# A change to a kernel

A Trainium2 kernel in raw Bass. Each change is traced through the code before it is run; then its result is given, and at the end why.

## The inputs

From the reference program:

~~~python
D_MODEL = 1024
BATCH = 1
SEQ = 1024
DEPTH = 1
HEAD = 64
RMS_EPS = 1e-6
A_WIDTH = D_MODEL
A_HEADS = A_WIDTH // HEAD
DECAY_LORA = 64
ICL_LORA = 64
GATE_LORA = 128
VRES_LORA = 32
A_COLS = 3 * A_WIDTH + DECAY_LORA + ICL_LORA + GATE_LORA
A_SPLITS = (A_WIDTH, 2 * A_WIDTH, 3 * A_WIDTH, 3 * A_WIDTH + DECAY_LORA, 3 * A_WIDTH + DECAY_LORA + ICL_LORA)
GN_EPS = 64e-5
DILATION_GROUPS = ((128, 1), (512, 4), (2048, 16))
B_HEADS_PER_GROUP = 4
B_HEADS = B_HEADS_PER_GROUP * len(DILATION_GROUPS)
B_WIDTH = B_HEADS * HEAD
B_OUT = B_HEADS_PER_GROUP * HEAD
B_COLS = 3 * B_WIDTH
DIL_BLOCK = 128
ROPE_THETA = 10000.0
C_WIDTH = D_MODEL
C_GROUPS = 8
C_CHUNK = 128
C_COLS = 2 * C_WIDTH
LN_EPS = 1e-5
N_BRANCHES = 3
GATE_COLS = N_BRANCHES * D_MODEL
IN_COLS = A_COLS + B_COLS + C_COLS + GATE_COLS
IN_SPLITS = (A_COLS, A_COLS + B_COLS, A_COLS + B_COLS + C_COLS)
N_GROUPS = 4
EXPERTS_PER_GROUP = 8
N_EXPERTS = N_GROUPS * EXPERTS_PER_GROUP
TOP_K = 2
~~~

The reference program's inputs, by name, type and shape:

~~~text
x: float32 [1, 1024, 1024]
norm_mix: float32 [1, 1024]
w_in: float32 [1, 1024, 10752]
mu_a: float32 [1, 3328]
w_decay0: float32 [1, 1024]
w_decay2: float32 [1, 64, 1024]
a0: float32 [1, 1024]
a2: float32 [1, 64, 1024]
g2: float32 [1, 128, 1024]
k_k: float32 [1, 1024]
k_a: float32 [1, 1024]
r_k: float32 [1, 16, 64]
lnx_w: float32 [1, 1024]
lnx_b: float32 [1, 1024]
vres_mu: float32 [0, 32]
vres_w1: float32 [0, 1024, 32]
vres_w2: float32 [0, 32, 1024]
vres_b: float32 [0, 1024]
sgu_ln_w: float32 [1, 1024]
sgu_ln_b: float32 [1, 1024]
sgu_ws: float32 [1, 8, 128, 128]
sgu_bs: float32 [1, 8, 128]
gate_b: float32 [1, 3, 1024]
w_pa: float32 [1, 1024, 1024]
w_pb: float32 [1, 256, 1024]
w_pc: float32 [1, 1024, 1024]
w_out: float32 [1, 1024, 1024]
norm_ffn: float32 [1, 1024]
router_grp: float32 [1, 1024, 4]
router_grp_b: float32 [1, 4]
router_exp: float32 [1, 1024, 32]
router_exp_b: float32 [1, 32]
moe_w1: float32 [1, 32, 1024, 512]
moe_w3: float32 [1, 32, 1024, 512]
moe_w2: float32 [1, 32, 512, 1024]
norm_final: float32 [1024]
~~~

## The kernel

This version passes the check below. Parts that the changes do not touch are left out, as marked.

~~~python
from contextlib import ExitStack
import concourse.bass as bass
from concourse import mybir
import numpy as np
F32 = mybir.dt.float32
I32 = mybir.dt.int32
U32 = mybir.dt.uint32
ALU = mybir.AluOpType
ACT = mybir.ActivationFunctionType
AX = mybir.AxisListType
ds = bass.ds
P = 128
T = 1024
D = 1024
KT = D // P
NT = T // P
HALF = 512
HEAD = 64
A_WIDTH = D
PAIRS = A_WIDTH // P
# ... lines 21 to 39 left out
B_OUT = B_GROUP_HEADS * HEAD
# ... lines 41 to 47 left out
RMS_EPS = 1e-6
# ... lines 49 to 53 left out
N_EXPERTS = N_GROUPS * PER_GROUP
FF = D // 2
# ... lines 56 to 61 left out
UNITS = WHOLE + (SMALL + 1) // 2
TOP_HALF = 2 * WHOLE + SMALL
MAX_EXTRA = 24
LIST_STEPS = 7
EXTRA_RUN = 4
RING = 10
# ... lines 68 to 72 left out
def unit_order():
# ... lines 74 to 78 left out
    middle = (len(halves) + 1) // 2
# ... lines 80 to 139 left out
class Steps:
    def __init__(self, sem, names, lead):
        self.sem, self.names, self.lead, self.seen = sem, names, lead, 0
    def start(self, engine):
        engine.sem_inc(self.sem, self.lead * len(self.names))
    def mark(self, name):
        assert self.names[self.seen % len(self.names)] == name, (name, self.names[self.seen % len(self.names)])
        self.seen += 1
        return self.sem
    def after(self, name, i=0):
        return (i + self.lead) * len(self.names) + self.names.index(name) + 1
class Kit:
    def __init__(self, nc, tag, ctx, cleared_later=None):
        self.nc, self.tag, self.ctx, self.cleared_later = nc, tag, ctx, cleared_later
    def sb(self, name, shape, dt=F32):
        return self.ctx.enter_context(self.nc.sbuf_tensor(f"{self.tag}_{name}", shape, dt))
    def ps(self, name, shape, dt=F32):
        return self.ctx.enter_context(self.nc.psum_tensor(f"{self.tag}_{name}", shape, dt))
    def sem(self, name):
        if self.cleared_later is not None:
            self.cleared_later.append(self.nc.alloc_semaphore(f"{self.tag}_{name}"))
            return self.cleared_later[-1]
        return self.ctx.enter_context(self.nc.semaphore(f"{self.tag}_{name}"))
    def steps(self, name, names, lead=1):
        return Steps(self.sem(name), names, lead)
def weight_columns(w, col, n):
    return w[:, ds(col, n)].rearrange("(k p) n -> p k n", p=P)
def norm_block(nc, k, x, table_rows, ident_d, hT, table, ident, xt, diag, junk, stat, warm, blank, rows, pp, next_loads, next_clears, next_products):
    x_in = [k.sem(f"x_in{t}") for t in range(NT)]
# ... lines 169 to 175 left out
    mean, rstd, scaled, moved = (k.sem(f"norm_{n}") for n in ("mean", "rstd", "scaled", "hT"))
    turned = k.sem("norm_turned")
    prow = pp[:, 4, 0:N_ROWS]
    def bank2(b):
        return pp[:, b:b + 2, :].rearrange("p a n -> p (a n)")
# ... lines 181 to 260 left out
def phase_rwkv(nc, x, table_rows, w_in, w_decay2, a2, g2, cd, hT, table, ident, ya_d, z_channel, z_token, blocks_g, blocks_t, blocks_n, w0, w0_in):
    marks = []
    with ExitStack() as ctx:
# ... lines 264 to 301 left out
        pp = k.ps("pp", [P, 8, HALF])
# ... lines 303 to 335 left out
        def bank2(b):
            return pp[:, b:b + 2, :].rearrange("p a n -> p (a n)")
# ... lines 338 to 409 left out
        xt = [flat[:, t * D:(t + 1) * D] for t in range(NT - 1)]
# ... lines 411 to 473 left out
        def _(pe):
# ... lines 475 to 593 left out
            def turn(p, j):
                if j == 0:
                    pe.wait_ge(PV["Kh"], p + 1)
                    pe.wait_ge(PV["Bh"], p + 1)
                    pe.wait_ge(PV["vadd"], p + 1)
                    if p:
                        pe.wait_ge(PV["Sf"], NCH * p)
                if j == 1:
                    pe.wait_ge(side_out, first_unit(p))
                if j >= 2:
                    pe.wait_ge(PA["TT"], 8 * p + j - 1)
                for a, x in enumerate((at, Kh, v, Bh)):
                    mm = pe.transpose(pp[:, turn_bank(j), a * P:(a + 1) * P], x[:, j * P:(j + 1) * P], ident[:, :])
                mm.then_inc(PM["turn"], 1)
# ... lines 608 to 923 left out
        def _(dve):
# ... lines 925 to 984 left out
                dve.tensor_tensor(kx[:, :], kx[:, :], pinv[:, :], ALU.mult).then_inc(PV["kt"], 1)
# ... lines 986 to 1025 left out
            def invert(p):
# ... lines 1027 to 1030 left out
                for i in range(1, GRID):
                    left = tb[:, 0:i, 0:i].rearrange("p s q -> p q s")
                    right = gb[:, 0:i, i:i + 1].rearrange("p s o -> p o s").to_broadcast([P, i, i])
# ... lines 1034 to 1084 left out
                dve.tensor_tensor(Tt[:, ms, :], Tt[:, ms, :], units(1), ALU.add).then_inc(PV["T4"], 1)
# ... lines 1086 to 1173 left out
def phase_qkv(nc, w_in, w_pc, w0, w0_in, z_u, z_v, ws, bs, ln_w, ln_b, cd, hT, ident, QK, VS, yC, y_extra, rows):
    with ExitStack() as ctx:
# ... lines 1176 to 1185 left out
        st = [k.sb(f"st{u}", [P, 2, 6]) for u in range(2)]
        ag = [k.sb(f"ag{u}", [P, 2]) for u in range(2)]
        rs = [k.sb(f"rs{u}", [P, 1]) for u in range(2)]
        pp = k.ps("pp", [P, 8, HALF])
# ... lines 1190 to 1196 left out
        proj = k.sem("proj")
# ... lines 1198 to 1210 left out
        V = {n: k.sem(f"dve_{n}") for n in ("sin", "cos", "rot", "stats", "mean", "eps", "rstd", "norm", "w", "b", "bias", "out")}
        block = ctx.enter_context(nc.Block())
        def bank2(b):
            return pp[:, b:b + 2, :].rearrange("p a n -> p (a n)")
# ... lines 1215 to 1423 left out
    for group, first, count, windows, blk in SEGMENTS:
        tiles += [(group, first + i, windows, blk) for i in range(max(count, 1))]
    return tiles
def phase_attend(nc, cd, scratch, z_gate, w_pc, ya_d, QK, VS, ident, table, yA, yB, yC, mT, w_pa, w_pb, wp0, wp0_in, w0_in):
    with ExitStack() as ctx:
# ... lines 1429 to 1446 left out
        pp = k.ps("pp", [P, 8, HALF])
# ... lines 1448 to 1460 left out
        V = {n: k.sem(f"dve_{n}") for n in ("mask", "max", "m", "neg", "rden", "O")}
# ... lines 1462 to 1493 left out
        def _(sp):
# ... lines 1495 to 1503 left out
            for r in range(ROUNDS):
# ... lines 1505 to 1509 left out
                if 2 <= r < 6:
                    part = slice(2 * (r - 2), 2 * (r - 1))
# ... lines 1512 to 1588 left out
        def _(act):
            def queries(r):
                for u, n, group, j, windows, blk in pair(r):
# ... lines 1592 to 1594 left out
                    act.activation(q[u][:, :, :], src.rearrange("p a r l -> p a (r l)"), ACT.Copy).then_inc(A["q"], 1)
            def gate(kt):
                act.wait_ge(gate_in[kt // 4], 16)
                act.activation(mT[:, kt, :], mT[:, kt, :], ACT.Sigmoid, bias=table[:, gate_c + kt:gate_c + kt + 1]).then_inc(gate_ok, 1)
            queries(0)
            for r in range(ROUNDS):
# ... lines 1601 to 1610 left out
                for u, n, group, j, windows, blk in pair(r):
                    act.wait_ge(PT, n + 1)
                    act.activation(by_bank(sm[u][:, :, 0:windows * P]), scores_of(u, windows), ACT.Copy).then_inc(A["PT"], 1)
# ... lines 1614 to 1619 left out
            act.activation(yB[:, :, :].rearrange("p c t -> p (c t)"), pp[:, 0:4, :].rearrange("p b n -> p (b n)"),
                           ACT.Copy).then_inc(CA, 1)
        @block.vector
        def _(dve):
# ... lines 1624 to 1630 left out
            for r in range(ROUNDS):
# ... lines 1632 to 1656 left out
                for u, n, group, j, windows, blk in pair(r):
                    dve.wait_ge(A["e"], H * n + H)
                    dve.reciprocal(mx[u][:, 2, :], ob[u][:, B_OUT + H:B_OUT + 2 * H]).then_inc(V["rden"], 1)
# ... lines 1660 to 1666 left out
            def link(ins):
                step[0] += 1
                ins.then_inc(CV, 1)
# ... lines 1670 to 1697 left out
def phase_merge(nc, z_gates, w_pa, w_pb, yA, yB, table, mT, w_out, wo, wo_in, wp0, wp0_in, spare):
    with ExitStack() as ctx:
        k = Kit(nc, "merge", ctx)
        Q = KT // 2
        HK = KT // 2
        zg = [k.sb(f"zg{u}", [P, 2, T]) for u in range(2)]
        wp = [wp0] + [k.sb(f"wp{u}", [P, KT + 2, P]) for u in range(1, 4)]
        T1, T2, T3, T4 = (spare[:, i // 2, (i % 2) * HK * HALF:(i % 2 + 1) * HK * HALF].rearrange("p (k n) -> p k n", k=HK) for i in range(4))
        Ss = [[spare[:, 2, (4 * u + i) * HALF:(4 * u + i + 1) * HALF].rearrange("p (k n) -> p k n", k=HK) for i in range(4)] for u in range(2)]
        m1, e1, e3 = ([spare[:, 3, (2 * i + u) * HALF:(2 * i + u + 1) * HALF] for u in range(2)] for i in range(3))
        pr = [spare[:, 3, (6 + b) * HALF:(7 + b) * HALF] for b in range(2)]
        pp = k.ps("pp", [P, 8, HALF])
# ... lines 1710 to 1713 left out
        m1_s = k.sem("m1_copied")
        V = k.sem("dve")
        block = ctx.enter_context(nc.Block())
        gate_b = ROWS["gate_b"][0]
        marks = {}
        def product(q, name):
            return len(MERGE_ORDER) * q + MERGE_ORDER.index(name) + 1
        def bank(q, name):
            return pp[:, (product(q, name) - 1) % 8, :]
        def corner(kt, lower):
            return wp[kt % 4][:, HK * lower:HK * lower + HK, :]
        def columns(h):
            return slice(h * HALF, (h + 1) * HALF)
        B11, B12, B21, B22 = (yA[:, HK * lower:HK * lower + HK, columns(h)] for lower in range(2) for h in range(2))
        @block.vector
        def _(dve):
            count = [0]
            def op(ins, name):
                count[0] += 1
                marks[name] = count[0]
                ins.then_inc(V, 1)
            def after(name):
                dve.wait_ge(V, marks[name])
            def weight_sums(q):
                a, b = 2 * q, 2 * q + 1
                s1, s2, s3, s4 = Ss[q % 2]
                dve.wait_ge(w_s[a % 4], 32 * (a // 4) + 32)
                dve.wait_ge(w_s[b % 4], 32 * (b // 4) + 32)
                if q >= 2:
                    dve.wait_ge(mm_done, product(q - 2, "M7"))
# ... lines 1744 to 1756 left out
            def gated_bank(bank, kt, h, b, name):
                dve.wait_ge(gates, 2 * kt + b + 1)
                if ("pr", b) in marks:
                    dve.wait_ge(V, marks["pr", b])
# ... lines 1761 to 1763 left out
                if (kt, h) in marks:
                    dve.wait_ge(V, marks[kt, h])
# ... lines 1766 to 1768 left out
            op(dve.tensor_tensor(T1, B12, B11, ALU.subtract), "T1")
            weight_sums(0)
            after("T1")
            op(dve.tensor_tensor(T2, B22, T1, ALU.subtract), "T2")
            op(dve.tensor_tensor(T3, B22, B12, ALU.subtract), "T3")
            after("T2")
            op(dve.tensor_tensor(T4, B21, T2, ALU.subtract), "T4")
            for q in range(Q):
                u, a, b = q % 2, 2 * q, 2 * q + 1
                dve.wait_ge(m1_s, q + 1)
                dve.wait_ge(mm_done, product(q, "M2"))
                if q >= 2:
                    after(f"addC21{q - 2}")
                op(dve.tensor_tensor(e3[u], m1[u], bank(q, "M2"), ALU.add), f"C11{q}")
                after(f"C11{q}")
                gated(e3[u], a, 0, 0, f"C11{q}")
                dve.wait_ge(mm_done, product(q, "M6"))
                if q >= 2:
                    after(f"addC12{q - 2}")
                op(dve.tensor_tensor(e1[u], m1[u], bank(q, "M6"), ALU.add), f"E1{q}")
                if q + 1 < Q:
                    weight_sums(q + 1)
                dve.wait_ge(mm_done, product(q, "M7"))
                after(f"E1{q}")
                after(f"addC11{q}")
                op(dve.tensor_tensor(e3[u], e1[u], bank(q, "M7"), ALU.add), f"E2{q}")
                after(f"E2{q}")
                op(dve.tensor_tensor(e1[u], e1[u], bank(q, "M5"), ALU.add), f"F{q}")
                op(dve.tensor_tensor(m1[u], e3[u], bank(q, "M5"), ALU.add), f"C22{q}")
                after(f"F{q}")
                op(dve.tensor_tensor(e1[u], e1[u], bank(q, "M3"), ALU.add), f"C12{q}")
# ... lines 1800 to 1803 left out
                for n in range(2):
                    dve.wait_ge(mm_done, product(q, f"PB{n}"))
                    gated_bank(bank(q, f"PB{n}"), a, n, 1, f"PB{n}{q}")
                dve.wait_ge(mm_done, product(q, "M4"))
                op(dve.tensor_tensor(e3[u], e3[u], bank(q, "M4"), ALU.add), f"C21{q}")
                after(f"C21{q}")
                gated(e3[u], b, 0, 0, f"C21{q}")
                for n in range(2, 4):
                    dve.wait_ge(mm_done, product(q, f"PB{n}"))
                    gated_bank(bank(q, f"PB{n}"), b, n - 2, 1, f"PB{n}{q}")
        @block.sync
        def _(sp):
            def weights(q):
                for kt in (2 * q, 2 * q + 1):
                    u = kt % 4
                    if q >= 2:
                        sp.wait_ge(mm_done, product(q - 2, "PB3"))
# ... lines 1821 to 1823 left out
            def gates_in(q):
                for u in range(2):
                    if q:
                        sp.wait_ge(V, marks[f"multPB{2 * u + 1}{q - 1}"])
# ... lines 1828 to 1832 left out
            sp.dma_start(wo, w_out.rearrange("(k p) n -> p k n", p=P)).then_inc(wo_in, 16)
# ... lines 1834 to 1837 left out
            sp.wait_ge(wo_in, 16)
        @block.tensor
        def _(pe):
            def claim(q, name):
                n = product(q, name) - 1 - 8
                if n >= 0:
                    pe.wait_ge(V, marks[LAST_READ[MERGE_ORDER[n % len(MERGE_ORDER)]] + str(n // len(MERGE_ORDER))])
                return bank(q, name)
            def multiply(q, name, left, right):
                out = claim(q, name)
                for c in range(HK):
                    mm = pe.matmul(out, left[:, c, :], right[:, c, :], start=c == 0, stop=c == HK - 1)
                mm.then_inc(mm_done, 1)
# ... lines 1851 to 1856 left out
            for q in range(Q):
                a, b = 2 * q, 2 * q + 1
                s1, s2, s3, s4 = Ss[q % 2]
                pe.wait_ge(w_s[a % 4], 32 * (a // 4) + 32)
                multiply(q, "M1", corner(a, 0), B11)
                pe.wait_ge(V, marks[f"S1{q}"])
                pe.wait_ge(V, marks["T1"])
                multiply(q, "M5", s1, T1)
                multiply(q, "M2", corner(a, 1), B21)
                pe.wait_ge(V, marks[f"S2{q}"])
                pe.wait_ge(V, marks["T2"])
                multiply(q, "M6", s2, T2)
                pe.wait_ge(V, marks[f"S4{q}"])
                multiply(q, "M3", s4, B22)
                pe.wait_ge(V, marks["T3"])
                multiply(q, "M7", s3, T3)
                branch_b(q, 0)
                branch_b(q, 1)
                pe.wait_ge(V, marks["T4"])
                pe.wait_ge(w_s[b % 4], 32 * (b // 4) + 32)
                multiply(q, "M4", corner(b, 1), T4)
# ... lines 1878 to 1880 left out
        def _(act):
# ... lines 1882 to 1885 left out
                    act.activation(zg[kt % 2][:, b, :], zg[kt % 2][:, b, :], ACT.Sigmoid, bias=table[:, col:col + 1]).then_inc(gates, 1)
            for q in range(Q):
                act.wait_ge(mm_done, product(q, "M1"))
                if q >= 2:
                    act.wait_ge(V, marks[f"addC22{q - 2}"])
# ... lines 1891 to 1898 stand in the diff
        wr = k.sb("wr", [P, KT, 40])
        rb = k.sb("rb", [P, 40])
        xt = [free[:, u, :] for u in range(2)]
        h2 = [free[:, 2 + u, :] for u in range(2)]
        hb = [free[:, 4 + u, :].rearrange("p (k n) -> p k n", k=KT) for u in range(2)]
        hot = free[:, 4:6, :].rearrange("p a n -> p (a n)").rearrange("p (j t n) -> p j t n", j=2, t=NT)
        junk = free[:, 6, :]
        ramp = free[:, 8, 0:2 * NT * (NB + 1)].rearrange("p (j t b) -> p j t b", j=2, t=NT)
        st = [k.sb(f"st{u}", [P, 4]) for u in range(2)]
        cst = {name: moe["lists"][name] if name in moe["lists"] else k.sb(name, [P, n]) for name, n in ROUTE_TABLES.items()}
        LG = k.sb("LG", [P, NT, 40])
# ... lines 1910 to 1927 left out
        over = moe["over"]
# ... lines 1929 to 1936 left out
        pp = k.ps("pp", [P, 8, HALF])
        x_in = [k.sem(f"x_in{u}") for u in range(2)]
# ... lines 1939 to 1942 left out
        proj = k.sem("proj")
        turned = k.sem("turned")
        logits = k.sem("logits")
        counted = k.sem("counted")
        ranked = k.sem("ranked")
        placed = k.sem("placed")
# ... lines 1949 to 1955 stand in the diff
        pos = pp[:, 7, 0:NT * N_EXPERTS].rearrange("p (t e) -> p t e", t=NT)
        tot = pp[:, 0, 0:N_EXPERTS]
# ... lines 1958 to 1970 stand in the diff
                marks[name] = step[0]
                ins.then_inc(C, 1)
                dve.wait_ge(C, step[0])
            def choose(t):
                if t == 0:
                    dve.wait_ge(in_s, 16 * (5 + tables))
                link(dve.max(g8[:, t, :], LG[:, t, 0:8]))
                link(dve.max_index(gi[:, t, :], g8[:, t, :], LG[:, t, 0:8]))
# ... lines 1979 to 1981 left out
                link(dve.tensor_tensor(em[:, t, :].rearrange("p (g e) -> p g e", g=4),
                                       LG[:, t, 8:40].rearrange("p (g e) -> p g e", g=4),
                                       wide(goh[:, t, :].unsqueeze(2), [P, 4, 8]), ALU.add))
                link(dve.max(e8[:, t, :], em[:, t, :]))
                link(dve.max_index(ei[:, t, :], e8[:, t, :], em[:, t, :]))
                link(dve.tensor_copy(ef[:, t, :], ei[:, t, 0:2]))
# ... lines 1988 to 2008 stand in the diff
                if t == 0:
                    dve.wait_ge(in_s, 16 * (5 + tables))
# ... lines 2011 to 2024 stand in the diff
            link(dve.tensor_scalar(key_col[0:E, :], tot_col[:, 0:1], float(E), cst["rank_col"][0:E, :], ALU.mult, ALU.add))
            link(dve.tensor_scalar(above[0:E, :], key[0:E, :], key_col[0:E, :], None, ALU.is_lt), "above")
            dve.wait_ge(ranked, 1)
            link(dve.tensor_copy(rank[:, :], rank_pp))
# ... lines 2029 to 2035 left out
            link(dve.tensor_tensor(exc[:, :], tot, cap[:, :], ALU.subtract))
            link(dve.tensor_tensor(cnt[:, :, :], wide(exc[:, :].unsqueeze(2), [P, E, 8]),
                                   wide(cst["thresholds"][:, :].unsqueeze(1), [P, E, 8]), ALU.is_gt))
# ... lines 2039 to 2041 left out
            link(dve.tensor_tensor(over[:, 2, :], over[:, 1, :], over[:, 0, :], ALU.subtract))
            link(dve.tensor_scalar(over[:, 3, :], over[:, 2, :], float(SLOTS), float(UNITS * SLOTS), ALU.mult, ALU.add))
            link(dve.tensor_tensor(over[:, 3, :], over[:, 3, :], cap[:, :], ALU.subtract))
# ... lines 2045 to 2075 left out
            link(dve.tensor_copy(unit_i[:, :], uf[:, :]))
# ... lines 2077 to 2080 left out
            link(dve.reciprocal(wts[:, 0, :], sums[:, :, 2]))
            link(dve.tensor_tensor(wts[:, 1, :], wts[:, 0, :], ex[:, :, 4], ALU.mult))
        @block.sync
        def _(sp):
            sp.dma_start(xt[0], x[0:P, :]).then_inc(x_in[0], 16)
            sp.dma_start(xt[1], x[P:2 * P, :]).then_inc(x_in[1], 16)
# ... lines 2087 to 2089 left out
            sp.dma_start(nf[:, :], norm_ffn.rearrange("k p -> (k p)").rearrange("(p k) -> p k", p=P)).then_inc(in_s, 16)
            sp.dma_start(rb[:, 0:4], rb_g.partition_broadcast(P)).then_inc(in_s, 16)
            sp.dma_start(rb[:, 8:40], rb_e.partition_broadcast(P)).then_inc(in_s, 16)
            for name in ROUTE_TABLES:
                sp.dma_start(cst[name][:, :], cd[name]).then_inc(in_s, 16)
# ... lines 2095 to 2103 stand in the diff
                    sp.wait_ge(A.sem, A.after("squares", t))
                    sp.dma_start(xt[u], x[(t + 2) * P:(t + 3) * P, :]).then_inc(x_in[u], 16)
            for u in range(2):
                sp.wait_ge(x2_out[u], 16 * NT // 2)
                sp.wait_ge(h2_out[u], 16 * NT // 2)
        @block.gpsimd
        def _(pool):
            pool.memset(wr[:, :, :], 0.0).then_inc(cleared, 1)
            pool.memset(rb[:, :], NEG).then_inc(cleared, 1)
            for u in range(2):
                pool.wait_ge(h2_out[u], 16 * NT // 2)
            pool.wait_ge(C, marks["tokens"])
            for n in range(2):
                pool.indirect_dma_start(moe["xg"][n][:, :], None, h2_d,
                                        bass.IndirectOffsetOnAxis(ap=tok_u[:, n:n + 1], axis=0)).then_inc(moe["x_s"][n], 16)
        @block.tensor
        def _(pe):
# ... lines 2121 to 2132 stand in the diff
            def logit(t):
# ... lines 2134 to 2140 stand in the diff
            def earlier(dst, ts):
                for i in ts:
                    pe.matmul(dst, cst["ones"][:, :], O[:, 2, i, :], start=i == 0, stop=False)
# ... lines 2144 to 2161 stand in the diff
            earlier(tot, range(NT - 1))
            for i in range(NT - 1):
                pe.matmul(tot_col, O[:, 2, i, :], cst["ones"][:, 0:N_EXPERTS], start=i == 0, stop=False)
            place(NT - 1)
            pe.matmul(tot_col, O[:, 2, NT - 1, :], cst["ones"][:, 0:N_EXPERTS], start=False, stop=True)
            pe.matmul(tot, cst["ones"][:, :], O[:, 2, NT - 1, :], start=False, stop=True).then_inc(counted, 1)
            pe.wait_ge(C, marks["above"])
# ... lines 2169 to 2173 left out
            for j in range(2):
                for t in range(NT):
                    pe.wait_ge(C, marks[f"hot{j}{t}"])
                    mm = pe.matmul(table_pp, hot[:, j, t, :], ramp[:, j, t, :], start=j + t == 0, stop=j == 1 and t == NT - 1)
            mm.then_inc(placed, 1)
            spin(TABLE_SPINS)
        @block.scalar
        def _(act):
# ... lines 2182 to 2195 stand in the diff
            act.activation(ex[:, :, :].rearrange("p t g -> p (t g)"), ex[:, :, :].rearrange("p t g -> p (t g)"),
                           ACT.Exp).then_inc(exps, 1)
def expert_loads():
    loads, last = [], {}
# ... lines 2200 to 2207 left out
def phase_experts(nc, moe, w_d, h2_d, y_d, x2_d, x2, nf, ident, tok_u, unit_i, extra_i, slot_u, wts, norm_final, out, spare):
    with ExitStack() as ctx:
# ... lines 2210 to 2217 left out
        st = k.sb("st", [P, NT, 4])
        pp = k.ps("pp", [P, 8, HALF])
# ... lines 2220 to 2230 left out
        place = {load: i for i, load in enumerate(loads)}
# ... lines 2232 to 2234 left out
        V = k.steps("more_dve", ["xT", "hid"], 2)
        Q = k.steps("more_pool", ["ix"], 2)
        nf_in, spread, summed, added, squares, mean, roots, rstd, scaled, stored = (
            k.sem(f"last_{n}") for n in ("nf_in", "spread", "summed", "added", "squares", "mean", "roots", "rstd", "scaled", "stored"))
# ... lines 2239 to 2245 left out
        def bank2(b):
            return pp[:, b:b + 2, :].rearrange("p a n -> p (a n)")
# ... lines 2248 to 2271 left out
        def _(sp):
# ... lines 2273 to 2282 left out
            sp.dma_start(x2[:, :, :], x2_d.rearrange("(t p) n -> p t n", p=P)).then_inc(x2_in, 16)
# ... lines 2284 to 2295 left out
            for t in range(NT):
                sp.wait_ge(scaled, t + 1)
                sp.dma_start(out[t * P:(t + 1) * P, :], x2[:, t, :]).then_inc(stored, 16)
            sp.wait_ge(stored, 16 * NT)
        @block.gpsimd
        def _(pool):
            for n in range(2, N):
                pool.wait_ge(turned, n - 1)
                pool.indirect_dma_start(xg[n % 2][:, :], None, h2_d,
                                        bass.IndirectOffsetOnAxis(ap=tok_u[:, BLOCK_OF[n]:BLOCK_OF[n] + 1], axis=0)).then_inc(x_s[n % 2], 16)
            Q.start(pool)
            pool.wait_ge(turned, N)
            def body(i):
                pool.wait_ge(M.sem, M.after("turn", i - 1))
                pool.tensor_copy(ix[:, :], tok_u[:, ds(i + UNITS, 1)]).then_inc(Q.mark("ix"), 1)
# ... lines 2311 to 2319 left out
            for t in range(NT):
                for j in range(2):
                    pool.indirect_dma_start(gathered[t][j], None, y_d,
                                            bass.IndirectOffsetOnAxis(ap=slot_u[:, j, t:t + 1], axis=0)).then_inc(y_in[t], 16)
        @block.tensor
        def _(pe):
            def turn(n):
                pe.wait_ge(x_s[n % 2], 16 * (n // 2) + 16)
                if n:
                    pe.wait_ge(xT_s, n)
                for kt in range(KT):
                    mm = pe.transpose(bank2(0)[:, kt * P:(kt + 1) * P], xg[n % 2][:, kt * P:(kt + 1) * P], ident[:, :])
                mm.then_inc(turned, 1)
# ... lines 2333 to 2349 left out
            def lower(n):
                landed(pe, "w2", n)
                pe.wait_ge(hidT_s, n + 1)
                if n:
                    pe.wait_ge(copied, n)
                many = len(RANKS[n])
                rows = P // many
                for c in range(2):
                    for j in range(FF // P):
                        for h in range(many):
                            at = slice(h * rows, h * rows + rows)
                            mm = pe.matmul(pp[at, 6 + c, :], hidT[:, j, at], weights("w2", n, h)[0][:, j, c * HALF:(c + 1) * HALF],
                                           start=j == 0, stop=j == FF // P - 1)
                mm.then_inc(down, 1)
# ... lines 2364 to 2385 left out
            def body(i):
# ... lines 2387 to 2389 left out
                mm.then_inc(M.mark("turn"), 1)
                pe.wait_ge(more_w, 32 * i + 32)
                pe.wait_ge(V.sem, V.after("xT", i))
                for name, w, bank in (("w1", more1, 2), ("w3", more3, 3)):
# ... lines 2394 to 2397 left out
                    mm.then_inc(M.mark(name), 1)
# ... lines 2399 to 2404 left out
                mm.then_inc(M.mark("w2"), 1)
# ... lines 2406 to 2420 left out
        def _(act):
            for n in range(N + 1):
# ... lines 2423 to 2427 left out
                if n:
# ... lines 2429 to 2432 left out
                    act.activation(yo[u][:, :], bank2(6), ACT.Copy).then_inc(copied, 1)
# ... lines 2434 to 2437 left out
            def body(i):
# ... lines 2439 to 2442 left out
                act.activation(act_h[:, :], pp[:, 2, :], ACT.Silu).then_inc(A.mark("silu"), 1)
                act.wait_ge(M.sem, M.after("w2", i))
                act.wait_ge(more_y, 16 * i + 16)
                act.activation(yo[0][:, :], bank2(6), ACT.Copy).then_inc(A.mark("y"), 1)
# ... lines 2447 to 2449 left out
            for t in range(NT):
                if t in PE_TILES:
                    act.wait_ge(summed, PE_TILES.index(t) + 1)
# ... lines 2453 to 2457 left out
                act.activation(junk, total, ACT.Square, accum_out=st[:, t, 0:1]).then_inc(squares, 1)
                act.wait_ge(mean, t + 1)
                act.activation(st[:, t, 2:3], st[:, t, 1:2], ACT.Sqrt).then_inc(roots, 1)
        @block.vector
        def _(dve):
            nf_all = nf[:, :].unsqueeze(2).to_broadcast([P, KT, P])
            def scale(n):
# ... lines 2465 to 2467 left out
                dve.tensor_tensor(xT[n % 2][:, :, :], bank2(0).rearrange("p (k n) -> p k n", k=KT), nf_all, ALU.mult).then_inc(xT_s, 1)
            def overflow_list():
                step = [0]
                def link(ins):
                    step[0] += 1
                    ins.then_inc(listed, 1)
# ... lines 2474 to 2482 left out
                link(dve.tensor_copy(moe["extra_i"][:, :], xf[:, :]))
            scale(0)
            overflow_list()
            for i, t in enumerate(PE_TILES):
                for j in range(2):
                    dve.tensor_scalar(diag[i][j], ident[:, :], wts[:, j, t:t + 1], None, ALU.mult).then_inc(spread, 1)
# ... lines 2489 to 2503 left out
            def body(i):
                dve.wait_ge(M.sem, M.after("turn", i))
                dve.tensor_tensor(xT[0][:, :, :], bank2(0).rearrange("p (k n) -> p k n", k=KT), nf_all, ALU.mult).then_inc(V.mark("xT"), 1)
                dve.wait_ge(M.sem, M.after("w3", i))
                dve.wait_ge(A.sem, A.after("silu", i))
                dve.tensor_tensor(hid[:, :], pp[:, 3, :], act_h[:, :], ALU.mult).then_inc(V.mark("hid"), 1)
            each(dve, body)
            def add(t):
                n = 2 * (t - sum(i < t for i in PE_TILES))
                dve.wait_ge(y_in[t], 32)
                for j in range(2):
                    dve.scalar_tensor_tensor(out=x2[:, t, :], in0=gathered[t][j], scalar=wts[:, j, t:t + 1], in1=x2[:, t, :],
                                             op0=ALU.mult, op1=ALU.add).then_inc(added, 1)
                    dve.wait_ge(added, n + j + 1)
            def normalise(t):
                dve.wait_ge(squares, t + 1)
                dve.tensor_scalar(st[:, t, 1:2], st[:, t, 0:1], 1.0 / D, RMS_EPS, ALU.mult, ALU.add).then_inc(mean, 1)
                dve.wait_ge(roots, t + 1)
                dve.reciprocal(st[:, t, 3:4], st[:, t, 2:3]).then_inc(rstd, 1)
                dve.wait_ge(rstd, t + 1)
                total = bank2(summed_bank(t)) if t in PE_TILES else x2[:, t, :]
                dve.scalar_tensor_tensor(out=x2[:, t, :], in0=total, scalar=st[:, t, 3:4], in1=gain, op0=ALU.mult, op1=ALU.mult).then_inc(scaled, 1)
# ... lines 2526 to 2536 left out
def program(nc, d, c, out):
    with ExitStack() as ctx:
        k = Kit(nc, "main", ctx)
        ident = k.sb("ident", [P, P])
        table = k.sb("table", [P, N_ROWS])
        slot_u = k.sb("slot_u", [P, 2, NT], U32)
        wts = k.sb("wts", [P, 2, NT])
        extra_i = k.sb("extra_i", [P, MAX_EXTRA + 1], I32)
        tok_u = k.sb("tok_u", [P, UNITS + MAX_EXTRA], U32)
        unit_i = k.sb("unit_i", [P, 1], I32)
        nf = k.sb("nf", [P, KT])
        with ExitStack() as mixers:
# ... lines 2549 to 2553 left out
            yAB = k.sb("yAB", [P, PAIRS + B_OUT // P, T])
            with ExitStack() as attention:
# ... lines 2556 to 2559 left out
                phase_qkv(nc, d["w_in"], d["w_pc"], wp0[:, 0:KT, :], w0_in, d["z_channel"][3 * D:, :], d["z_token"], d["sgu_ws"], d["sgu_bs"], d["sgu_ln_w"], d["sgu_ln_b"],
                          c, hT, ident, QK, VS, yC, d["y"][UNITS * SLOTS:, :], yAB)
                mT, yA, yB = hT, yAB[:, 0:PAIRS, :], yAB[:, PAIRS:, :]
                phase_attend(nc, c, d["attn"], d["z_channel"][2 * D:3 * D, :], d["w_pc"], d["ya"], QK, VS, ident, table, yA, yB, yC, mT, d["w_pa"], d["w_pb"], wp0, wp0_in, w0_in)
            with ExitStack() as weights:
                kw = Kit(nc, "moe", weights)
                own_ring = kw.sb("ring", [P, RING - 4, KT * FF])
                ring = [own_ring[:, s, :] for s in range(RING - 4)]
                ring += [mT[:, 4 * s:4 * s + 4, :].rearrange("p k n -> p (k n)") for s in range(2)]
                ring += [yAB[:, 4 * s:4 * s + 4, :].rearrange("p k n -> p (k n)") for s in range(2)]
                wo = own_ring[:, 4:6, :].rearrange("p s (k n) -> p (s k) n", n=D)
                wo_in = kw.sem("wo_in")
                phase_merge(nc, d["z_channel"], d["w_pa"], d["w_pb"], yA, yB, table, mT, d["w_out"], wo, wo_in, wp0, wp0_in, own_ring[:, 0:4, :])
                w_d = {"w1": d["moe_w1"], "w3": d["moe_w3"], "w2": d["moe_w2"]}
                moe = {"ring": ring, "extra_i": extra_i, "w_s": [kw.sem(f"w_s{s}") for s in range(RING)],
                       "x_s": [kw.sem(f"x_s{u}") for u in range(2)], "xg": [kw.sb(f"xg{u}", [P, D]) for u in range(2)]}
                moe["over"], moe["xf"] = kw.sb("over", [P, 5, N_EXPERTS]), kw.sb("xf", [P, MAX_EXTRA + 1])
                moe["lists"] = {name: kw.sb(name, [P, ROUTE_TABLES[name]]) for name in ("extra_ids", "expert_ids")}
                def fetch(engine, i):
                    w, rank = expert_loads()[0][i]
                    dst = ring[i].rearrange("p (k n) -> p k n", k=KT if w != "w2" else FF // P)
# ... lines 2581 to 2587 stand in the diff
    import concourse.bacc as bacc
    from concourse.bass_utils import run_bass_kernel_spmd as run
    nc = bacc.Bacc("TRN2", target_bir_lowering=False, num_devices=1)
    arrays, d, c = {}, {}, {}
    def give(name, a):
# ... lines 2593 to 2597 left out
    d["x"] = give("x", inputs["x"].reshape(T, D))
# ... lines 2599 to 2606 left out
    for name, shape in (("attn", (3, T, OUT_W)), ("x2", (T, D)), ("h2", (T, D)),
# ... lines 2608 to 2614 left out
~~~

## The check

Each version is built for the chip and then run in the instruction-level simulator with its race detector on. The run must end, and the outputs must be finite and agree with the reference within bounds. A version can fail by a data race, a semaphore race, a deadlock, NaN or inf, wrong values, a read of memory that it has not written, or a refusal by the build. The simulator fills memory that was never written with NaN and refuses most reads of bytes that still belong to an earlier tile.

## Change 1, to the kernel above

~~~diff
--- before.py
+++ after.py
@@ -1891,8 +1891,11 @@
                 act.activation(m1[q % 2], bank(q, "M1"), ACT.Copy).then_inc(m1_s, 1)
                 sigmoids(2 * q)
                 sigmoids(2 * q + 1)
+OUT_ORDER = ["M1", "M2", "M5", "M6", "M3", "M7", "M4"]
+OUT_LAST_READ = {"M1": "M1", "M2": "C11", "M5": "F", "M6": "E1", "M3": "C12", "M7": "E2", "M4": "C21"}
+OUT_PAIRS = 3
 def phase_out(nc, x, wr_g, wr_e, rb_g, rb_e, norm_ffn, cd, mT, wo, wo_in, free, ident, x2_d, h2_d, nf,
-              slot_u, wts, unit_i, extra_i, tok_u, moe):
+              slot_u, wts, unit_i, extra_i, tok_u, moe, sums_room):
     with ExitStack() as ctx:
         k = Kit(nc, "out", ctx)
         NB = UNITS + MAX_EXTRA
@@ -1949,7 +1952,10 @@
         exps = k.sem("exps")
         C = k.sem("routed")
         A = k.steps("act", ["squares", "root"], 2)
-        V = k.steps("dve", ["x2", "mean", "rstd", "h2", "hb", "logits"], 2)
+        V = {n: k.sem(f"dve_{n}") for n in ("x2", "mean", "rstd", "h2", "hb", "logits")}
+        blocks = k.sem("blocks")
+        parts = k.sem("parts")
+        m1_s = k.sem("m1_copied")
         block = ctx.enter_context(nc.Block())
         marks = {}
         tables = len(ROUTE_TABLES)
@@ -1958,13 +1964,23 @@
         tot_col = pp[0:N_EXPERTS, 2, 0:N_EXPERTS]
         rank_pp = pp[:, 3, 0:N_EXPERTS]
         table_pp = pp[:, 1, 0:NB + 1]
+        HK = KT // 2
+        T1, T2, T3, T4 = (sums_room[:, i // 2, (i % 2) * HK * HALF:(i % 2 + 1) * HK * HALF].rearrange("p (k n) -> p k n", k=HK) for i in range(4))
+        s1, s2, s3, s4 = (free[:, 7 + 2 * (i // 2), (i % 2) * HALF:(i % 2 + 1) * HALF].rearrange("p (k n) -> p k n", k=HK) for i in range(4))
+        m1, e1, f1 = (k.sb(n, [P, HALF]) for n in ("m1", "e1", "f1"))
+        B11, B12, B21, B22 = (wo[:, HK * lower:HK * lower + HK, h * HALF:(h + 1) * HALF] for lower in range(2) for h in range(2))
         def bank2(b):
             return pp[:, b:b + 2, :].rearrange("p a n -> p (a n)")
+        def product(q, name):
+            return len(OUT_ORDER) * q + OUT_ORDER.index(name) + 1
+        def block_bank(q, name):
+            return pp[:, (product(q, name) - 1) % 4, :]
+        def corner(t, lower):
+            return mT[:, HK * lower:HK * lower + HK, t * P:(t + 1) * P]
         def wide(ap, shape):
             return ap.to_broadcast(shape)
         @block.vector
         def _(dve):
-            V.start(dve)
             step = [0]
             def link(ins, name=None):
                 step[0] += 1
@@ -1988,21 +2004,79 @@
                 for j in range(2):
                     link(dve.tensor_scalar(O[:, j, t, :], cst["expert_ids"][:, :], ef[:, t, j:j + 1], None, ALU.is_equal))
                 link(dve.tensor_tensor(O[:, 2, t, :], O[:, 0, t, :], O[:, 1, t, :], ALU.add), f"chosen{t}")
+            count = [0]
+            def op(ins, name):
+                count[0] += 1
+                marks[name] = count[0]
+                ins.then_inc(parts, 1)
+            def after(name):
+                dve.wait_ge(parts, marks[name])
+            def columns(h):
+                return slice(h * HALF, (h + 1) * HALF)
+            def token_sums(q, names):
+                a, b = 2 * q, 2 * q + 1
+                for name in names:
+                    if q:
+                        dve.wait_ge(blocks, product(q - 1, {"S1": "M5", "S2": "M6", "S3": "M7", "S4": "M3"}[name]))
+                    if name == "S1":
+                        op(dve.tensor_tensor(s1, corner(b, 0), corner(b, 1), ALU.add), f"S1{q}")
+                    elif name == "S2":
+                        after(f"S1{q}")
+                        op(dve.tensor_tensor(s2, s1, corner(a, 0), ALU.subtract), f"S2{q}")
+                    elif name == "S3":
+                        op(dve.tensor_tensor(s3, corner(a, 0), corner(b, 0), ALU.subtract), f"S3{q}")
+                    else:
+                        after(f"S2{q}")
+                        op(dve.tensor_tensor(s4, corner(a, 1), s2, ALU.subtract), f"S4{q}")
+            def add(x, part, name):
+                op(dve.tensor_tensor(x, x, part, ALU.add), name)
+                after(name)
+            def upper(q):
+                xa = xt[0]
+                dve.wait_ge(x_in[0], 16 * q + 16)
+                dve.wait_ge(m1_s, q + 1)
+                add(xa[:, columns(0)], m1[:, :], f"X11{q}")
+                if q:
+                    follow(2 * q - 2)
+                dve.wait_ge(blocks, product(q, "M2"))
+                add(xa[:, columns(0)], block_bank(q, "M2"), f"C11{q}")
+            def middle(q):
+                xa = xt[0]
+                dve.wait_ge(blocks, product(q, "M6"))
+                op(dve.tensor_tensor(e1[:, :], m1[:, :], block_bank(q, "M6"), ALU.add), f"E1{q}")
+                after(f"E1{q}")
+                op(dve.tensor_tensor(f1[:, :], e1[:, :], block_bank(q, "M5"), ALU.add), f"F{q}")
+                after(f"F{q}")
+                add(xa[:, columns(1)], f1[:, :], f"X12{q}")
+                dve.wait_ge(blocks, product(q, "M3"))
+                dve.tensor_tensor(xa[:, columns(1)], xa[:, columns(1)], block_bank(q, "M3"), ALU.add).then_inc(V["x2"], 1)
+            def lower(q):
+                xb = xt[1]
+                dve.wait_ge(x_in[1], 16 * q + 16)
+                add(xb[:, columns(1)], f1[:, :], f"X22{q}")
+                add(xb[:, columns(0)], e1[:, :], f"X21{q}")
+                dve.wait_ge(blocks, product(q, "M7"))
+                add(xb[:, columns(1)], block_bank(q, "M7"), f"C22{q}")
+                add(xb[:, columns(0)], block_bank(q, "M7"), f"E2{q}")
+                dve.wait_ge(blocks, product(q, "M4"))
+                dve.tensor_tensor(xb[:, columns(0)], xb[:, columns(0)], block_bank(q, "M4"), ALU.add).then_inc(V["x2"], 1)
             def residual(t):
                 u = t % 2
                 dve.wait_ge(x_in[u], 16 * (t // 2) + 16)
-                dve.wait_ge(proj, t + 1)
-                dve.tensor_tensor(xt[u], bank2(2 * u), xt[u], ALU.add).then_inc(V.mark("x2"), 1)
+                dve.wait_ge(proj, t - 2 * OUT_PAIRS + 1)
+                dve.tensor_tensor(xt[u], bank2(2 - 2 * u), xt[u], ALU.add).then_inc(V["x2"], 1)
+            def norm(t):
+                u = t % 2
                 dve.wait_ge(A.sem, A.after("squares", t))
-                dve.tensor_scalar(st[u][:, 1:2], st[u][:, 0:1], 1.0 / D, RMS_EPS, ALU.mult, ALU.add).then_inc(V.mark("mean"), 1)
+                dve.tensor_scalar(st[u][:, 1:2], st[u][:, 0:1], 1.0 / D, RMS_EPS, ALU.mult, ALU.add).then_inc(V["mean"], 1)
                 dve.wait_ge(A.sem, A.after("root", t))
-                dve.reciprocal(st[u][:, 3:4], st[u][:, 2:3]).then_inc(V.mark("rstd"), 1)
-                dve.wait_ge(V.sem, V.after("rstd", t))
+                dve.reciprocal(st[u][:, 3:4], st[u][:, 2:3]).then_inc(V["rstd"], 1)
+                dve.wait_ge(V["rstd"], t + 1)
                 if t >= 2:
                     dve.wait_ge(h2_out[u], 16 * (t // 2))
                     dve.wait_ge(turned, t - 1)
                 dve.tensor_scalar(h2[u].rearrange("t (k p) -> t k p", k=KT), xt[u].rearrange("t (p k) -> t k p", k=KT),
-                                  st[u][:, 3:4], None, ALU.mult).then_inc(V.mark("h2"), 1)
+                                  st[u][:, 3:4], None, ALU.mult).then_inc(V["h2"], 1)
             def logit(t):
                 u = t % 2
                 dve.wait_ge(turned, t + 1)
@@ -2011,14 +2085,44 @@
                 if t >= 2:
                     dve.wait_ge(logits, t - 1)
                 dve.tensor_tensor(hb[u], bank2(4).rearrange("p (k n) -> p k n", k=KT),
-                                  nf[:, :].unsqueeze(2).to_broadcast([P, KT, P]), ALU.mult).then_inc(V.mark("hb"), 1)
+                                  nf[:, :].unsqueeze(2).to_broadcast([P, KT, P]), ALU.mult).then_inc(V["hb"], 1)
                 dve.wait_ge(logits, t + 1)
-                dve.tensor_tensor(LG[:, t, :], pp[:, 6, 64 * u:64 * u + 40], rb[:, :], ALU.add).then_inc(V.mark("logits"), 1)
-                dve.wait_ge(V.sem, V.after("logits", t))
-            for t in range(NT):
-                residual(t)
+                dve.tensor_tensor(LG[:, t, :], pp[:, 6, 64 * u:64 * u + 40], rb[:, :], ALU.add).then_inc(V["logits"], 1)
+                dve.wait_ge(V["logits"], t + 1)
+            def follow(t):
                 logit(t)
                 choose(t)
+            dve.wait_ge(wo_in, 16)
+            token_sums(0, ("S1",))
+            op(dve.tensor_tensor(T1, B12, B11, ALU.subtract), "T1")
+            token_sums(0, ("S2",))
+            after("T1")
+            op(dve.tensor_tensor(T2, B22, T1, ALU.subtract), "T2")
+            token_sums(0, ("S4", "S3"))
+            op(dve.tensor_tensor(T3, B22, B12, ALU.subtract), "T3")
+            after("T2")
+            op(dve.tensor_tensor(T4, B21, T2, ALU.subtract), "T4")
+            for q in range(OUT_PAIRS):
+                a, b = 2 * q, 2 * q + 1
+                upper(q)
+                if q:
+                    follow(b - 2)
+                middle(q)
+                norm(a)
+                lower(q)
+                if q + 1 < OUT_PAIRS:
+                    token_sums(q + 1, ("S1",))
+                norm(b)
+                if q + 1 < OUT_PAIRS:
+                    token_sums(q + 1, ("S2", "S4", "S3"))
+            follow(NT - 4)
+            residual(NT - 2)
+            norm(NT - 2)
+            follow(NT - 3)
+            follow(NT - 2)
+            residual(NT - 1)
+            norm(NT - 1)
+            follow(NT - 1)
             E = N_EXPERTS
             dve.wait_ge(counted, 1)
             link(dve.scalar_tensor_tensor(out=key[:, :], in0=tot, scalar=float(E), in1=cst["rank_key"][:, :], op0=ALU.mult, op1=ALU.add))
@@ -2095,9 +2199,9 @@
             for t in range(NT):
                 u = t % 2
                 rows = slice(t * P, t * P + P)
-                sp.wait_ge(V.sem, V.after("x2", t))
+                sp.wait_ge(V["x2"], t + 1)
                 sp.dma_start(x2_d[rows, :], xt[u]).then_inc(x2_out[u], 16)
-                sp.wait_ge(V.sem, V.after("h2", t))
+                sp.wait_ge(V["h2"], t + 1)
                 sp.dma_start(h2_d[rows, :], h2[u]).then_inc(h2_out[u], 16)
                 if t + 2 < NT:
                     sp.wait_ge(x2_out[u], 16 * (t // 2) + 16)
@@ -2121,12 +2225,26 @@
             pe.wait_ge(wo_in, 16)
             def project(t, h, kts):
                 for kt in kts:
-                    mm = pe.matmul(pp[:, 2 * (t % 2) + h, :], mT[:, kt, t * P:(t + 1) * P],
+                    mm = pe.matmul(pp[:, 2 - 2 * (t % 2) + h, :], mT[:, kt, t * P:(t + 1) * P],
                                    wo[:, kt, h * HALF:(h + 1) * HALF], start=kt == 0, stop=kt == KT - 1)
                 return mm
+            def multiply(q, name, left, right):
+                n = product(q, name) - 1 - 4
+                if n >= 0:
+                    read = OUT_LAST_READ[OUT_ORDER[n % len(OUT_ORDER)]]
+                    if read == "M1":
+                        pe.wait_ge(m1_s, n // len(OUT_ORDER) + 1)
+                    elif read in ("C12", "C21"):
+                        pe.wait_ge(V["x2"], 2 * (n // len(OUT_ORDER)) + (1 if read == "C12" else 2))
+                    else:
+                        pe.wait_ge(parts, marks[f"{read}{n // len(OUT_ORDER)}"])
+                for c in range(HK):
+                    mm = pe.matmul(block_bank(q, name), left[:, c, :], right[:, c, :], start=c == 0, stop=c == HK - 1)
+                mm.then_inc(blocks, 1)
             def turn(t):
-                pe.wait_ge(V.sem, V.after("h2", t))
-                pe.wait_ge(V.sem, V.after("hb", t - 1))
+                pe.wait_ge(V["h2"], t + 1)
+                if t:
+                    pe.wait_ge(V["hb"], t)
                 for kt in range(KT):
                     mm = pe.transpose(bank2(4)[:, kt * P:(kt + 1) * P], h2[t % 2][:, kt * P:(kt + 1) * P], ident[:, :])
                 mm.then_inc(turned, 1)
@@ -2134,7 +2252,7 @@
                 u = t % 2
                 if t == 0:
                     pe.wait_ge(in_s, 16 * (5 + tables))
-                pe.wait_ge(V.sem, V.after("hb", t))
+                pe.wait_ge(V["hb"], t + 1)
                 for kt in range(KT):
                     mm = pe.matmul(pp[:, 6, 64 * u:64 * u + 40], hb[u][:, kt, :], wr[:, kt, :], start=kt == 0, stop=kt == KT - 1)
                 mm.then_inc(logits, 1)
@@ -2144,18 +2262,52 @@
             def place(t):
                 pe.wait_ge(C, marks[f"chosen{t}"])
                 return pe.matmul(pos[:, t, :], cst["before"][:, :], O[:, 2, t, :], start=t == 0, stop=True)
-            for t in range(NT):
-                pe.wait_ge(V.sem, V.after("x2", t - 2))
+            def chosen(t):
+                earlier(pos[:, t, :], range(t))
+                place(t)
+            for q in range(OUT_PAIRS):
+                a, b = 2 * q, 2 * q + 1
+                multiply(q, "M1", corner(a, 0), B11)
+                if q:
+                    logit(a - 2)
+                multiply(q, "M2", corner(a, 1), B21)
+                if q:
+                    turn(b - 2)
+                pe.wait_ge(parts, marks[f"S1{q}"])
+                pe.wait_ge(parts, marks["T1"])
+                multiply(q, "M5", s1, T1)
+                if q:
+                    logit(b - 2)
+                    chosen(a - 2)
+                pe.wait_ge(parts, marks[f"S2{q}"])
+                pe.wait_ge(parts, marks["T2"])
+                multiply(q, "M6", s2, T2)
+                if q:
+                    chosen(b - 2)
+                pe.wait_ge(parts, marks[f"S4{q}"])
+                multiply(q, "M3", s4, B22)
+                pe.wait_ge(parts, marks[f"S3{q}"])
+                pe.wait_ge(parts, marks["T3"])
+                multiply(q, "M7", s3, T3)
+                pe.wait_ge(parts, marks["T4"])
+                multiply(q, "M4", corner(b, 1), T4)
+                turn(a)
+            for t in range(2 * OUT_PAIRS, NT):
+                if t % 2:
+                    pe.wait_ge(parts, marks[f"E1{OUT_PAIRS - 1}"])
+                    pe.wait_ge(V["x2"], 2 * OUT_PAIRS)
+                else:
+                    pe.wait_ge(parts, marks[f"E2{OUT_PAIRS - 1}"])
+                    pe.wait_ge(V["x2"], 2 * OUT_PAIRS - 1)
                 project(t, 0, range(KT))
-                if t >= 1:
-                    turn(t - 1)
+                logit(t - 2)
+                turn(t - 1)
                 project(t, 1, range(3))
-                if t >= 1:
+                chosen(t - 2)
+                if t == NT - 1:
                     logit(t - 1)
                 project(t, 1, range(3, KT)).then_inc(proj, 1)
-                if t >= 1:
-                    earlier(pos[:, t - 1, :], range(t - 1))
-                    place(t - 1)
+            chosen(NT - 2)
             turn(NT - 1)
             earlier(pos[:, NT - 1, :], range(NT - 1))
             logit(NT - 1)
@@ -2182,14 +2334,23 @@
             A.start(act)
             for t in range(NT):
                 u = t % 2
-                act.wait_ge(V.sem, V.after("x2", t))
+                if t % 2 == 0 and t // 2 < OUT_PAIRS:
+                    act.wait_ge(blocks, product(t // 2, "M1"))
+                    if t:
+                        act.wait_ge(parts, marks[f"E1{t // 2 - 1}"])
+                    act.activation(m1[:, :], block_bank(t // 2, "M1"), ACT.Copy).then_inc(m1_s, 1)
+                act.wait_ge(V["x2"], t + 1)
                 act.wait_ge(A.sem, A.after("squares", t - 1))
                 act.activation(junk, xt[u], ACT.Square, accum_out=st[u][:, 0:1]).then_inc(A.mark("squares"), 1)
-                act.wait_ge(V.sem, V.after("mean", t))
+                act.wait_ge(V["mean"], t + 1)
                 act.activation(st[u][:, 2:3], st[u][:, 1:2], ACT.Sqrt).then_inc(A.mark("root"), 1)
-                if t < 4:
+                if t < 2:
                     moe["fetch"](act, t)
-            act.wait_ge(proj, NT)
+                if t == 2 * OUT_PAIRS - 1:
+                    act.wait_ge(blocks, product(OUT_PAIRS - 1, "M4"))
+                    for i in range(2, 4):
+                        moe["fetch"](act, i)
+            act.wait_ge(proj, NT - 2 * OUT_PAIRS)
             for i in range(4, STATIC_LOADS):
                 moe["fetch"](act, i)
             act.wait_ge(C, marks["exponents"])
@@ -2581,7 +2742,7 @@
                     engine.dma_start(dst, w_d[w][rank].rearrange("(p k) n -> p k n", p=P)).then_inc(moe["w_s"][i], 16)
                 moe["fetch"] = fetch
                 phase_out(nc, d["x"], d["router_grp"], d["router_exp"], d["router_grp_b"], d["router_exp_b"], d["norm_ffn"], c,
-                          mT, wo, wo_in, yAB, ident, d["x2"], d["h2"], nf, slot_u, wts, unit_i, extra_i, tok_u, moe)
+                          mT, wo, wo_in, yAB, ident, d["x2"], d["h2"], nf, slot_u, wts, unit_i, extra_i, tok_u, moe, own_ring[:, 2:4, :])
                 phase_experts(nc, moe, w_d, d["h2"], d["y"], d["x2"], mT, nf, ident, tok_u, unit_i, extra_i, slot_u, wts, d["norm_final"], out,
                               yAB[:, PAIRS:, :])
 def kernel(**inputs):
~~~

### Trace

1. Hunks in order.
- New `OUT_ORDER`, `OUT_LAST_READ`, `OUT_PAIRS = 3`; `phase_out` gains `sums_room`.
- The `V` Steps object becomes six plain semaphores; `blocks`, `parts`, `m1_s` are new.
- T1..T4 live in `sums_room`; s1..s4 in `free` rows 7 and 9; m1, e1, f1 are new SBUF [P,512]. Helpers `product`, `block_bank` (banks 0-3), `corner` are added.
- DVE: `token_sums`, `upper`, `middle`, `lower`, `norm`, `follow`; `residual` serves tiles 6 and 7 only, and its banks are swapped.
- SP: waits are renamed to plain counts.
- PE: `multiply`, new order, tail loop t=6,7, `chosen`.
- ACT: the m1 copy is added; fetches 2 and 3 move later; the proj wait becomes 2.
- The caller passes `own_ring[:, 2:4, :]`.

2. Algebra. A11=corner(a,0), A12=corner(a,1), A21=corner(b,0), A22=corner(b,1). S1=A21+A22, S2=S1-A11, S3=A11-A21, S4=A12-S2. T1=B12-B11, T2=B22-T1, T3=B22-B12, T4=B21-T2. These are Winograd's sums with T4 negated, so M4 is added. `upper` gives M1+M2 in xa left. `middle` gives M1+M6+M5+M3 in xa right. `lower` gives f1+M7 = M1+M6+M5+M7 in xb right, and e1+M7+M4 in xb left. All four blocks are right. The B tuple iterates lower first and then h, giving (0,0),(0,1),(1,0),(1,1), which matches its names.

3. Shapes. A T slice is 4*512=2048 floats, two per 4096-float ring slot. An s slice is 512 = 4*128, two per row. Rows 7 and 9 exist, since yAB has 8+2 rows. Printed users of `free` are xt 0-1, h2 2-3, hb and hot 4-5, junk 6, ramp 8: disjoint. Lines 1910 to 1927 are left out and are not guessed at.

4. Banks, (product-1)%4. q0: M1 0, M2 1, M5 2, M6 3, M3 0, M7 1, M4 2. q1: M1 3, M2 0, M5 1, M6 2, M3 3, M7 0, M4 1. q2: M1 2, M2 3, M5 0, M6 1, M3 2, M7 3, M4 0. Does each reuse wait for the last reader of product n-4? M3(0) waits m1_s 1; M7(0) waits C11_0; M4(0) waits F0; M1(1) waits E1_0; M2(1) waits x2>=1, which is M3(0)'s reader; M5(1) waits E2_0. M7 is read by C22 and then E2, and E2 is the later. M6(1) waits x2>=2. In q2, M2 waits x2>=3 and M6 waits x2>=4. Every reuse is covered at bank level, so the PSUM collision described by the Trainium skill's "PSUM — Partial Sum Buffer" page cannot arise here.

5. Tail banks. `project(6)` writes 2 and 3: M3(2) was read by x2=5 and M7(2) by E2_2, and both are waited. `project(7)` writes 0 and 1: M4(2) by x2=6 and M6(2) by E1_2, waited. `residual` reads `bank2(2 - 2 * u)`, i.e. 2 and 0, matching. Later `tot` (bank 0) and `tot_col` (bank 2) come after `logit(7)`, whose hb>=8 follows both residual reads on DVE.

6. Could the engines wait in a circle? q0: DVE X11 needs m1_s 1, from M1. C11_0 frees M7, F0 frees M4, M3 gives x2=1. `norm(0)` needs only ACT. `lower(0)` needs M7 and M4, both issued before `turn(0)`, which needs h2>=1 from `norm(0)`. ACT at t=2 comes after tile 1's root; DVE reaches `norm(1)` before `upper(1)`. Closed.

7. q1: PE M1, then `logit(0)` needs hb 1. DVE does X11_1 (M1 finished) and then `follow(0)` with turned 1. PE M2 and `turn(1)` follow; DVE C11_1 and `follow(1)` want turned 2, then logits 2, which PE gives after M5. M5 needs S1_1 and E2_0, both earlier. `chosen(0)`, M6 (S2_1, x2>=2), `chosen(1)`, M3, M7, M4 (F1) and `turn(2)` follow. q2 repeats with `follow(2)` and `follow(3)`.

8. Tail: `logit(4)` needs hb 5 from `follow(4)`, placed before `residual(6)`. `turn(5)` has h2 6. `chosen(4)` precedes proj 1. At t=7: `logit(5)` needs hb 6, from `follow(5)` after `norm(6)`; `turn(6)` needs h2 7; `logit(6)` needs hb 7 from `follow(6)`, placed before `residual(7)`. proj 2 satisfies `t - 2 * OUT_PAIRS + 1` at t=7. No cycle is found.

9. Reads on DVE of its own writes: the Trainium skill's "VectorE: DVE Perf Modes" page says DRAIN does not make these safe. Each `add` waits on itself; E1 and F have `after`; S2 waits S1, S4 waits S2; T2 waits T1, T4 waits T2. The final x2 adds are followed by `norm`, whose `squares` wait passes through ACT's x2 wait. LG is waited through `V["logits"], t + 1`.

10. Overwrites. m1(q) waits E1_{q-1}, the last read, with X11 earlier in that queue. s1..s4 wait M5, M6, M7, M3 of q-1. h2[u] keeps turned t-1 and h2_out. hb[u] keeps logits t-1. xt reload keeps the x2_out, squares and h2 waits. hb(t-1) before `turn(t)` is kept as `V["hb"], t`. Bank 6: `logit(t+1)` needs hb t+2, which DVE issues after the LG wait.

11. Is the T room overwritten by weights? Slots 2 and 3 are fetched after `blocks >= 21`, when PE has finished every product; slots 0 and 1 hold nothing of this phase. Slots 4 and up wait proj 2, after all wo and mT readers; DVE's sums precede M3(2) and M7(2).

12. Counters. `blocks` is raised by PE only, `parts` and each V by DVE only, m1_s by ACT only; increments follow each engine's order. x_in[u] has one DMA outstanding. The names `E1{q}`, `F{q}`, `S1{q}` are filled by the vector block, before tensor and scalar are traced.

13. Accumulation bits: `chosen(t)` runs `earlier` (start at i=0) and then `place` with no other group in bank 7; the split `project(t, 1)` stays alone in its bank.

14. Space: 6 KiB is added. Merge held zg 16 KiB and wp 15 KiB beside the same ring; here xg takes 8 KiB, and the routing tiles come on top. The exact sum cannot be formed, but room appears to remain. m1, e1, f1 are allocated after `nc.Block()`, so they are released before the block closes; the next phase's instructions still come later.

15. Weighing: no certain fault was found. The riskiest new access is PE's `project(7)` into banks 0 and 1, closed by `pe.wait_ge(V["x2"], 2 * OUT_PAIRS)` with the E1 mark. Residual risk lies in left-out users of `free` rows 7 and 9, the unseen space total, and rounding that flips a routing tie. The forecast is a pass.

Verdict before the run: it passes the check (chance of passing: 80 in 100).

### Result

The version passed the check. It also gave the right result on a Trainium2 chip.

## Why change 1 passed

A near version deadlocked:

~~~text
DeadlockException: Deadlock detected!
simulate(): machine quiescent with 41 timeline(s) still parked — deadlock:
  core 0 I-13928: parked on SemWait { wait: SyncWait { sync_type: semaphore, id: 211, ant_name: Some("out_blocks"), wait_mode: sem_ge_imm, wait_value: Some(9), wait_reg: None }, receive_overhead_ns: 7 }
  core 0 I-14448: parked on SemWait { wait: SyncWait { sync_type: semaphore, id: 205, ant_name: Some("out_dve_x2"), wait_mode: sem_ge_imm, wait_value: Some(3), wait_reg: None }, receive_overhead_ns: 0 }
[cut]
~~~

From that version to this one:

~~~diff
--- before.py
+++ after.py
@@ -2037,4 +2037,6 @@
                 dve.wait_ge(m1_s, q + 1)
                 add(xa[:, columns(0)], m1[:, :], f"X11{q}")
+                if q:
+                    follow(2 * q - 2)
                 dve.wait_ge(blocks, product(q, "M2"))
                 add(xa[:, columns(0)], block_bank(q, "M2"), f"C11{q}")
@@ -2105,5 +2107,4 @@
                 upper(q)
                 if q:
-                    follow(a - 2)
                     follow(b - 2)
                 middle(q)
~~~

It could most easily have broken between DVE and PE at the head of pair q=1. On PE, `multiply(q, "M1", ...)` is followed by `logit(a - 2)`, which waits `pe.wait_ge(V["hb"], t + 1)`, so `hb` 1, before M2 is issued. That increment comes from DVE's `follow(0)`. In `upper(1)`, `follow(2 * q - 2)` stands before `dve.wait_ge(blocks, product(q, "M2"))`, so DVE supplies `hb` 1 after needing only M1 of this pair, through `m1_s`.

The near version called `follow(a - 2)` only after `upper(q)`. DVE then waited for `product(1, "M2")` = 7 + 1 + 1 = 9, while PE could not issue M2 until `follow(0)` had run. The message shows exactly a park on `out_blocks` >= 9. The other printed park, `out_dve_x2` >= 3, is a downstream wait for tile 2, likely on SP or ACT. PE's own `hb` wait is not in the visible part of the message, so that half of the cycle is read from the code.

The deciding rule comes from the code: each engine's stream blocks in order at its wait, so the increment PE needs must precede DVE's wait for PE's next product. The chip run also gave the right result.

The trace in hindsight. Step 7 decided it: it places DVE's `follow(0)` after X11_1 and before C11_1, against PE's M1, `logit(0)`, M2. This is the order whose reversal deadlocked. Steps 6 and 8 clear the first pair and the tail in the same way.

The bank sequence in step 4, recounted from `(product(q, name) - 1) % 4`, holds, as do the tail waits of step 5.

Step 14 rested on a space total that cannot be formed, and step 3 on left-out lines for `free`. The result settles that the build had room and that no conflict or routing flip appeared in these runs. Step 11 did not trace ring slots 8 and 9, which lie over `yAB` rows 0 to 7: slot 8 over `xt` and `h2`, slot 9 over `hb`, `hot`, `junk` and the row of s1 and s2; whether `STATIC_LOADS` reaches them is not printed.

To carry over. When work for an earlier tile is interleaved into two engines' in-order streams, write both streams side by side and check that each increment the other engine needs is issued before the wait for that engine's next product.
